# A change to a kernel

A Trainium2 kernel in Tile. Each change is traced through the code before it is run; then its result is given, and at the end why.

## The inputs

From the reference program:

~~~python
D_MODEL = 1024
BATCH = 1
SEQ = 256
DEPTH = 2
GRID_W = 64
NORM_EPS = 1e-6
NA_HEADS = 8
NA_HEAD_DIM = 64
NA_WIDTH = NA_HEADS * NA_HEAD_DIM
NA_KH_MAX = 8
NA_KW = 16
SSD_D_INNER = D_MODEL
SSD_HEAD_DIM = 64
SSD_HEADS = SSD_D_INNER // SSD_HEAD_DIM
SSD_GROUPS = 4
SSD_STATE = 128
SSD_CONV = 4
SSD_CHUNK = 128
SSD_CONV_DIM = SSD_D_INNER + 2 * SSD_GROUPS * SSD_STATE
DT_MIN = 0.001
DT_MAX = 0.1
EVEN_SPLITS = [NA_WIDTH, 2 * NA_WIDTH, 3 * NA_WIDTH,
               3 * NA_WIDTH + SSD_D_INNER,
               3 * NA_WIDTH + SSD_D_INNER + SSD_CONV_DIM]
EVEN_IN_WIDTH = 3 * NA_WIDTH + SSD_D_INNER + SSD_CONV_DIM + 2 * SSD_HEADS
EVEN_MIX_WIDTH = NA_WIDTH + SSD_D_INNER
GQA_HEADS = 16
GQA_KV_HEADS = 4
GQA_HEAD_DIM = 64
GQA_Q_WIDTH = GQA_HEADS * GQA_HEAD_DIM
GQA_KV_WIDTH = GQA_KV_HEADS * GQA_HEAD_DIM
ODD_IN_WIDTH = GQA_Q_WIDTH + 2 * GQA_KV_WIDTH
ROPE_THETA = 10000.0
Q_BLOCK = 128
FFN_HIDDEN = -(-8 * D_MODEL // (3 * 256)) * 256
N_ODD = DEPTH // 2
def setup_inputs(seed=0):
    out = dict(first_inputs(seed))
    for name, value in second_inputs(seed + 1).items():
        if name != "x":
            out[name + "_2"] = value
    return out
def setup_inputs(seed=0):
    import zlib
    import numpy as np
    out = dict(_drawn_inputs(seed))
    spreads = {}
    factors = {'na_q_norm': 8.0,
     'na_k_norm': 8.0,
     'na_rel_bias': 8.0,
     'ssd_conv_b': 4.103,
     'ssd_D': 6.524,
     'ssd_out_norm': 3.158,
     'odd_mix_norm': 8.0,
     'gqa_q_norm': 8.0,
     'gqa_k_norm': 8.0,
     'ffn_norm': 2.9,
     'g_attn_grp_2': 21.872,
     'g_pool_grp_2': 22.448,
     'g_ple_2': 20.202,
     'g_mix_pre_2': 8.0,
     'pool_scale_2': 8.0,
     'g_mix_post_2': 8.0,
     'g_ffn_pre_2': 8.0,
     'g_ffn_post_2': 8.0}
    for name, (base, spread) in spreads.items():
        noise = np.random.default_rng([zlib.crc32(name.encode()), seed]).standard_normal(out[name].shape)
        drawn = base * np.exp(spread * noise) if base else spread * noise
        out[name] = __import__('jax').numpy.asarray(drawn.astype(out[name].dtype))
    for name, factor in factors.items():
        out[name] = (out[name] * factor).astype(out[name].dtype)
    return out
~~~

## The kernel

This version passes the check below. Parts that the changes do not touch are left out, as marked.

~~~python
import math
from contextlib import ExitStack
import concourse.bass as bass
import concourse.tile as tile
from concourse import mybir
from concourse._compat import with_exitstack
F32 = mybir.dt.float32
F32R = mybir.dt.float32r
I32 = mybir.dt.int32
AF = mybir.ActivationFunctionType
ALU = mybir.AluOpType
AX = mybir.AxisListType
PSUM = bass.MemoryType.PSUM
P = 128
D = 1024
T = 256
NT = 2
KD = 8
FF = 2816
FC = 11
FK = 22
EPS = 1e-6
NEG = -1.0e30
PV = {}
# ... lines 25 to 32 left out
NPV = _o
BV = {}
# ... lines 35 to 38 left out
NBV = _o
CV = {}
# ... lines 41 to 47 left out
NCV = _o
@with_exitstack
def model_kernel(ctx, tc, a, out, stop=None):
    nc = tc.nc
    vec, act, pe, gp = nc.vector, nc.scalar, nc.tensor, nc.gpsimd
    cpool = ctx.enter_context(tc.tile_pool(name="cpool", bufs=1))
    wraw = ctx.enter_context(tc.tile_pool(name="wraw", bufs=3))
    wsp = ctx.enter_context(tc.tile_pool(name="wsp", bufs=6))
    sm = ctx.enter_context(tc.tile_pool(name="sm", bufs=2))
    ps = ctx.enter_context(tc.tile_pool(name="ps", bufs=4, space=PSUM))
    x = [cpool.tile([P, D], F32, tag=f"x{t}", name=f"x{t}") for t in range(NT)]
    pv = cpool.tile([P, NPV], F32, tag="pv", name="pv")
    cst = cpool.tile([P, NCV], F32, tag="cst", name="cst")
    bv = cpool.tile([P, NBV], F32, tag="bv", name="bv")
    def pcol(name, i):
        o = PV[name][0] + i
        return pv[:, o:o + 1]
    def cc(name):
        return cst[:, CV[name][0]:CV[name][1]]
    def brow(name):
        return bv[:, BV[name][0]:BV[name][1]]
    ident = cc("ident")
    mhalf = cpool.tile([P, 16], F32, tag="mhalf", name="mhalf")
    gp.memset(mhalf, -0.5)
    def acc_tile(nm):
        return ps.tile([P, 512], F32, tag="acc", name=nm, bufs=4)
    def sc_tile(nm):
        return ps.tile([P, 512], F32, tag="sc", name=nm, bufs=2)
    def tp_tile(nm):
        return ps.tile([P, 512], F32, tag="tp", name=nm, bufs=2)
    def wload(src, k0, kn, nm, cols=512):
        raw = wraw.tile([P, 4, 512], F32, tag="raw", name=f"raw_{nm}_{k0}")
        nc.sync.dma_start(raw[:, 0:kn, 0:cols], src[:, k0:k0 + kn, :])
        res = []
        for i in range(0, kn, 2):
            n = min(2, kn - i)
            wh = wsp.tile([P, 2, 512], F32R, tag="wh", name=f"wh_{nm}_{k0 + i}")
            wl = wsp.tile([P, 2, 512], F32R, tag="wl", name=f"wl_{nm}_{k0 + i}")
            act.copy(wh[:, 0:n, 0:cols], raw[:, i:i + n, 0:cols])
            vec.tensor_tensor(out=wl[:, 0:n, 0:cols], in0=raw[:, i:i + n, 0:cols],
                              in1=wh[:, 0:n, 0:cols].bitcast(F32), op=ALU.subtract)
            for j in range(n):
                res.append((wh[:, j, 0:cols], wl[:, j, 0:cols]))
        return res
    def mm3(acc, x2, w2, start, stop):
        pe.matmul(acc, lhsT=x2[0], rhs=w2[0], start=start, stop=False)
        pe.matmul(acc, lhsT=x2[0], rhs=w2[1], start=False, stop=False)
        pe.matmul(acc, lhsT=x2[1], rhs=w2[0], start=False, stop=stop)
    later = []
    def defer(n, fn):
        later.append([n, fn])
    def tick():
        for e in later:
            e[0] -= 1
        for e in [e for e in later if e[0] <= 0]:
            later.remove(e)
            e[1]()
    def flush():
        while later:
            tick()
    def run(gen, n=None):
        while n is None or n > 0:
            try:
                next(gen)
            except StopIteration:
                return
            if n is not None:
                n -= 1
    def gemm(src, K, xf, done, nm, touter=0, kfirst=0, klast=None, accs=None, cols=512, pre=None):
        klast = K if klast is None else klast
        if accs is None:
            accs = [acc_tile(f"acc_{nm}_{t}") for t in range(NT)]
        pend = []
        for k0 in range(kfirst, klast, 4):
            kn = min(4, klast - k0)
            ws = pre[k0:k0 + kn] if pre is not None else wload(src, k0, kn, nm, cols)
            for i in range(kn):
                k = k0 + i
                if klast == K and k >= K - touter:
                    pend.append((k, ws[i]))
                    continue
                for t in range(NT):
                    mm3(accs[t][:, 0:cols], xf(k, t), ws[i], k == 0, k == K - 1)
                if k == K - 1:
                    for t in range(NT):
                        done(t, accs[t])
                tick()
                yield
        if pend:
            for t in range(NT):
                for k, w in pend:
                    mm3(accs[t][:, 0:cols], xf(k, t), w, k == 0, k == K - 1)
                done(t, accs[t])
                tick()
                yield
    def gp_rms(ss_ap, n, width, nm, r=None):
        ms = sm.tile([P, n], F32, tag="gms", name=f"ms_{nm}", bufs=4)
        if r is None:
            r = sm.tile([P, n], F32, tag="gr", name=f"r_{nm}", bufs=8)
        gp.tensor_scalar(out=ms, in0=ss_ap, scalar1=1.0 / width, scalar2=EPS, op0=ALU.mult, op1=ALU.add)
        gp.tensor_tensor(out=r, in0=ms, in1=mhalf[:, 0:n], op=ALU.pow)
        return r
    def sqsum(src, acc_ap, nm):
        j = sm.tile([P, 512], F32, tag="junk", name=f"junk_{nm}", bufs=1)
        act.activation(j[:, 0:src.shape[-1]], src, AF.Square, accum_out=acc_ap)
    def softplus(v, n, nm):
        nv = sm.tile([P, n], F32, tag="sp0", name=f"sp0_{nm}", bufs=1)
        e = sm.tile([P, n], F32, tag="sp1", name=f"sp1_{nm}", bufs=1)
        z = sm.tile([P, n], F32, tag="sp2", name=f"sp2_{nm}", bufs=1)
        q = sm.tile([P, n], F32, tag="sp3", name=f"sp3_{nm}", bufs=1)
        z2 = sm.tile([P, n], F32, tag="sp4", name=f"sp4_{nm}", bufs=1)
        vec.scalar_tensor_tensor(out=nv, in0=v, scalar=-1.0, in1=v, op0=ALU.mult, op1=ALU.min)
        act.activation(e, nv, AF.Exp)
        vec.tensor_scalar(out=z, in0=e, scalar1=2.0, scalar2=None, op0=ALU.add)
        vec.reciprocal(out=z, in_=z)
        vec.tensor_tensor(out=z, in0=z, in1=e, op=ALU.mult)
        vec.tensor_tensor(out=z2, in0=z, in1=z, op=ALU.mult)
        vec.tensor_scalar(out=q, in0=z2, scalar1=1.0 / 17.0, scalar2=None, op0=ALU.mult)
        for d in (15, 13, 11, 9, 7, 5, 3):
            vec.scalar_tensor_tensor(out=q, in0=q, scalar=1.0 / d, in1=z2, op0=ALU.add, op1=ALU.mult)
        vec.scalar_tensor_tensor(out=q, in0=q, scalar=1.0, in1=z, op0=ALU.add, op1=ALU.mult)
        vec.tensor_scalar(out=z2, in0=v, scalar1=0.0, scalar2=None, op0=ALU.max)
        vec.scalar_tensor_tensor(out=q, in0=q, scalar=2.0, in1=z2, op0=ALU.mult, op1=ALU.add)
        return q
    def split_T(src, t, dst, kbase, gname, g0, nm, n=4):
        tp = tp_tile(f"tp_{nm}")
        for j in range(n):
            pe.transpose(tp[:, j * P:(j + 1) * P], src[:, j * P:(j + 1) * P], ident)
        if gname is None:
            h = dst[0][:, t, kbase:kbase + n, :]
            l = dst[1][:, t, kbase:kbase + n, :]
            tv = tp[:, 0:n * P].rearrange("p (k c) -> p k c", k=n)
            act.copy(h, tv)
            vec.tensor_tensor(out=l, in0=tv, in1=h.bitcast(F32), op=ALU.subtract)
            return
        for j in range(n):
            tv = tp[:, j * P:(j + 1) * P]
            h = dst[0][:, t, kbase + j, :]
            l = dst[1][:, t, kbase + j, :]
            g = pcol(gname, g0 + j)
            act.activation(h, tv, AF.Copy, scale=g)
            vec.scalar_tensor_tensor(out=l, in0=tv, scalar=g, in1=h.bitcast(F32),
                                     op0=ALU.mult, op1=ALU.subtract)
    def xT_alloc(nm):
        return tuple(cpool.tile([P, NT, KD, P], F32R, tag=f"xT{s}", name=f"xT{s}_{nm}") for s in "hl")
    def xT_acc(xT):
        return lambda k, t: (xT[0][:, t, k, :], xT[1][:, t, k, :])
    class Prep:
        def __init__(self, gname, nm):
            self.g, self.nm = gname, nm
            self.xT = xT_alloc(nm)
            self.ss = [sm.tile([P, 2], F32, tag=f"ss{t}", name=f"ss{t}_{nm}") for t in range(NT)]
            self.r = [None, None]
            self.cnt = [0, 0]
        def half(self, n, t):
            xh = x[t][:, n * 512:(n + 1) * 512]
            split_T(xh, t, self.xT, 4 * n, self.g, 4 * n, f"{self.nm}_{n}_{t}")
            sqsum(xh, self.ss[t][:, n:n + 1], f"{self.nm}_{n}_{t}")
            self.cnt[t] += 1
            if self.cnt[t] == 2:
                s = sm.tile([P, 1], F32, tag="sst", name=f"sst_{self.nm}_{t}")
                gp.tensor_tensor(out=s, in0=self.ss[t][:, 0:1], in1=self.ss[t][:, 1:2], op=ALU.add)
                self.r[t] = gp_rms(s, 1, D, f"{self.nm}_{t}")
    def resid(n, t, acc):
        xh = x[t][:, n * 512:(n + 1) * 512]
        vec.tensor_tensor(out=xh, in0=acc, in1=xh, op=ALU.add)
    def ffn_up(pool, src, xT, r, nm, touter0=0):
        hT = []
        for c in range(FC):
            hh = pool.tile([P, NT, 2, P], F32R, tag=f"hh{c}", name=f"hh{c}_{nm}")
            hl = pool.tile([P, NT, 2, P], F32R, tag=f"hl{c}", name=f"hl{c}_{nm}")
            hT.append((hh, hl))
        rh, rc = [], []
        for t in range(NT):
            u = sm.tile([P, 1], F32, tag="rh", name=f"rh_{nm}_{t}", bufs=4)
            v = sm.tile([P, 1], F32, tag="rc", name=f"rc_{nm}_{t}", bufs=4)
            gp.tensor_scalar(out=u, in0=r[t], scalar1=0.5, scalar2=None, op0=ALU.mult)
            gp.tensor_tensor(out=v, in0=u, in1=r[t], op=ALU.mult)
            rh.append(u)
            rc.append(v)
        for c in range(FC):
            hids = [None, None]
            def done(t, acc, c=c, hids=hids):
                th = pool.tile([P, 256], F32, tag="th", name=f"th_{nm}_{c}_{t}", bufs=2)
                tg = pool.tile([P, 256], F32, tag="tg", name=f"tg_{nm}_{c}_{t}", bufs=2)
                hid = pool.tile([P, 256], F32, tag="hid", name=f"hid_{nm}_{c}_{t}", bufs=3)
                act.activation(th, acc[:, 0:256], AF.Tanh, scale=rh[t])
                vec.scalar_tensor_tensor(out=tg, in0=th, scalar=1.0, in1=acc[:, 0:256],
                                         op0=ALU.add, op1=ALU.mult)
                vec.scalar_tensor_tensor(out=hid, in0=acc[:, 256:512], scalar=rc[t], in1=tg,
                                         op0=ALU.mult, op1=ALU.mult)
                hids[t] = hid
                if t == 1:
                    tp = tp_tile(f"tph_{nm}_{c}")
                    tv = tp.rearrange("p (t k c) -> p t k c", t=2, k=2)
                    for tt in range(NT):
                        for j in range(2):
                            pe.transpose(tv[:, tt, j, :], hids[tt][:, j * P:(j + 1) * P], ident)
                    act.copy(hT[c][0], tv)
                    vec.tensor_tensor(out=hT[c][1], in0=tv, in1=hT[c][0].bitcast(F32), op=ALU.subtract)
            run(gemm(src[c], KD, xT_acc(xT), done, f"{nm}u{c}", touter=touter0 if c == 0 else 0))
        return lambda k, t: (hT[k // 2][0][:, t, k % 2, :], hT[k // 2][1][:, t, k % 2, :])
    def attn_unit(pool, nm, qk, nk, bias, vf, oap, after=None):
        KT = nk // P
        n = 2 * KT
        st = {}
        def scores():
            sc = sc_tile(f"sc_{nm}")
            sv = sc[:, 0:2 * nk].rearrange("p (h k) -> p h k", h=2)
            for h in range(2):
                qk(h, sv[:, h, :])
            p = pool.tile([P, 512], F32, tag="sp", name=f"p_{nm}", bufs=3)
            pvw = p[:, 0:2 * nk].rearrange("p (h k) -> p h k", h=2)
            src = sv
            if bias is not None:
                vec.tensor_tensor(out=pvw, in0=sv, in1=bias(), op=ALU.add)
                src = pvw
            mx = sm.tile([P, 2], F32, tag="mx", name=f"mx_{nm}", bufs=4)
            su = sm.tile([P, 2], F32, tag="su", name=f"su_{nm}", bufs=4)
            vec.tensor_reduce(out=mx, in_=src, axis=AX.X, op=ALU.max, negate=True)
            for h in range(2):
                act.activation(pvw[:, h, :], src[:, h, :], AF.Exp, bias=mx[:, h:h + 1],
                               accum_out=su[:, h:h + 1])
            vec.reciprocal(out=su, in_=su)
            st.update(p=p, su=su)
        def transposes():
            tp = tp_tile(f"pt_{nm}")
            for i in range(n):
                pe.transpose(tp[:, i * P:(i + 1) * P], st["p"][:, i * P:(i + 1) * P], ident)
            pT = pool.tile([P, 512], F32, tag="pT", name=f"pT_{nm}", bufs=2)
            act.copy(pT[:, 0:n * P], tp[:, 0:n * P])
            st["pT"] = pT
        def values():
            o = tp_tile(f"o_{nm}")
            ov = o[:, 0:128].rearrange("p (h d) -> p h d", h=2)
            for h in range(2):
                for kt in range(KT):
                    i = h * KT + kt
                    pe.matmul(ov[:, h, :], lhsT=st["pT"][:, i * P:(i + 1) * P], rhs=vf(h, kt),
                              start=kt == 0, stop=kt == KT - 1)
            vec.tensor_tensor(out=oap, in0=ov, in1=st["su"].unsqueeze(2).to_broadcast([P, 2, 64]), op=ALU.mult)
            if after is not None:
                after()
        return scores, transposes, values
    def pipeline(units, dist):
        for slot in range(len(units) + dist[-1]):
            for j, d in enumerate(dist):
                if 0 <= slot - d < len(units):
                    units[slot - d][j]()
            tick()
            yield
    def weave(main, other, plan):
        for n in plan:
            run(main, 1)
            run(other, n)
        run(main)
        run(other)
    with ExitStack() as ph:
        E = ph.enter_context(tc.tile_pool(name="E", bufs=1))
        h0 = cpool.tile([P, KD, T], F32R, tag="xTh", name="h0")
        l0 = cpool.tile([P, KD, T], F32R, tag="xTl", name="l0")
        nc.sync.dma_start(pv, a["pvec"])
        warm = sm.tile([P, 1], F32, tag="warm", name="warm", bufs=1)
        act.activation(warm, mhalf[:, 0:1], AF.Exp)
        xts = [E.tile([P, 4, T], F32, tag="xs", name=f"xt{i}", bufs=2) for i in range(2)]
        ws_q, sqs = [], []
        for i in range(4):
            nc.sync.dma_start(xts[i // 2][:, 2 * (i % 2):2 * (i % 2) + 2], a["xT"][:, 2 * i:2 * i + 2])
            if i == 0:
                ws_q += wload(a["w_qkz"][0], 0, 1, "e0") + wload(a["w_qkz"][0], 1, 1, "e0")
            elif i == 1:
                ws_q += wload(a["w_qkz"][0], 2, 2, "e0")
            for k in (2 * i, 2 * i + 1):
                xt = xts[k // 4][:, k % 4, :]
                g = pcol("g_even", k)
                vec.tensor_scalar(out=h0[:, k, :], in0=xt, scalar1=g, scalar2=None, op0=ALU.mult)
                vec.scalar_tensor_tensor(out=l0[:, k, :], in0=xt, scalar=g,
                                         in1=h0[:, k, :].bitcast(F32), op0=ALU.mult, op1=ALU.subtract)
            sq = E.tile([P, 2, T], F32, tag="q2", name=f"sq{i}", bufs=6)
            act.activation(sq, xts[i // 2][:, 2 * (i % 2):2 * (i % 2) + 2], AF.Square)
            if i > 0:
                gp.tensor_tensor(out=sq, in0=sq, in1=sqs[-1], op=ALU.add)
            sqs.append(sq)
        def x0(k, t):
            return (h0[:, k, t * P:(t + 1) * P], l0[:, k, t * P:(t + 1) * P])
        nc.sync.dma_start(cst[:, 0:256], a["consts"][:, 0:256])
        ws_q += wload(a["w_qkz"][0], 4, 4, "e0")
        rbc = E.tile([P, T], F32, tag="rbc", name="rbc")
        rps = sc_tile("rps")
        r0 = [sm.tile([P, 1], F32, tag=f"r0_{t}", name=f"r0_{t}") for t in range(NT)]
        rh0 = [sm.tile([P, 1], F32, tag=f"rh0_{t}", name=f"rh0_{t}") for t in range(NT)]
        def sum_r():
            for t in range(NT):
                for i in range(2):
                    pe.matmul(rps[:, T + t:T + t + 1], lhsT=sqs[-1][:, i, t * P:(t + 1) * P], rhs=cc("ones")[:, 0:1],
                              start=i == 0, stop=i == 1)
            ss = sm.tile([P, 2], F32, tag="ss0", name="ss_in")
            act.copy(ss, rps[:, T:T + 2])
            for t in range(NT):
                gp_rms(ss[:, t:t + 1], 1, D, f"in{t}", r0[t])
                gp.tensor_scalar(out=rh0[t], in0=r0[t], scalar1=0.5, scalar2=None, op0=ALU.mult)
        defer(7, sum_r)
        def bcast_r():
            for t in range(NT):
                dg = E.tile([P, P], F32, tag="cy", name=f"dg{t}", bufs=2)
                vec.tensor_scalar(out=dg, in0=ident, scalar1=r0[t], scalar2=None, op0=ALU.mult)
                pe.matmul(rps[:, t * P:(t + 1) * P], lhsT=cc("ones"), rhs=dg, start=True, stop=True)
            act.copy(rbc, rps[:, 0:T])
        defer(8, bcast_r)
        cw = sm.tile([P, 64], F32, tag="cw", name="cw", bufs=1)
        cb = sm.tile([P, 16], F32, tag="cb", name="cb", bufs=1)
        gp.tensor_scalar(out=cw, in0=pv[:, PV["conv_w"][0]:PV["conv_w"][1]], scalar1=0.5, scalar2=None, op0=ALU.mult)
        gp.tensor_scalar(out=cb, in0=pv[:, PV["conv_b"][0]:PV["conv_b"][1]], scalar1=0.5, scalar2=None, op0=ALU.mult)
        xpads = []
        for i in range(3):
            xp = E.tile([P, 260], F32, tag=f"xp{i}", name=f"xp{i}")
            gp.memset(xp[:, 0:2], 0.0)
            gp.memset(xp[:, 258:260], 0.0)
            xpads.append(xp)
        bc = [E.tile([P, 2, T], F32, tag="bc", name=f"bc{i}", bufs=4) for i in range(4)]
        xs = [E.tile([P, D], F32, tag="xs", name=f"xs{t}", bufs=2) for t in range(NT)]
        def xbc_chunk(c):
            accs = [acc_tile(f"xbc{c}_{j}") for j in range(4)]
            for k0 in range(0, KD, 4):
                ws = wload(a["w_xbc"][c], k0, 4, f"xbc{c}")
                for i in range(4):
                    k = k0 + i
                    wh, wl = ws[i]
                    for j in range(4):
                        cs = slice(j * P, (j + 1) * P)
                        d = accs[j][:, 0:T]
                        pe.matmul(d, lhsT=wh[:, cs], rhs=h0[:, k, :], start=k == 0, stop=False)
                        pe.matmul(d, lhsT=wh[:, cs], rhs=l0[:, k, :], start=False, stop=False)
                        pe.matmul(d, lhsT=wl[:, cs], rhs=h0[:, k, :], start=False, stop=k == KD - 1)
                    if k < KD - 1:
                        tick()
                        yield
            sT = []
            for j in range(4):
                ch = c * 4 + j
                xp = xpads[j % 3]
                vec.tensor_tensor(out=xp[:, 2:258], in0=accs[j][:, 0:T], in1=rbc, op=ALU.mult)
                y = E.tile([P, T], F32, tag="cy", name=f"cy{ch}", bufs=2)
                act.activation(y, xp[:, 0:T], AF.Identity, scale=cw[:, ch:ch + 1], bias=cb[:, ch:ch + 1])
                for k in range(1, 4):
                    vec.scalar_tensor_tensor(out=y, in0=xp[:, k:k + T], scalar=cw[:, k * 16 + ch:k * 16 + ch + 1],
                                             in1=y, op0=ALU.mult, op1=ALU.add)
                th = E.tile([P, T], F32, tag="cth", name=f"cth{ch}", bufs=2)
                act.activation(th, y, AF.Tanh)
                if c >= 2:
                    dst = bc[(c - 2) * 2 + j // 2][:, j % 2, :]
                else:
                    dst = E.tile([P, T], F32, tag="xsT", name=f"xsT{ch}", bufs=4)
                    sT.append(dst)
                vec.scalar_tensor_tensor(out=dst, in0=th, scalar=1.0, in1=y, op0=ALU.add, op1=ALU.mult)
            if c < 2:
                for t in range(NT):
                    tp = tp_tile(f"txs{c}_{t}")
                    for j in range(4):
                        pe.transpose(tp[:, j * P:(j + 1) * P], sT[j][:, t * P:(t + 1) * P], ident)
                    act.copy(xs[t][:, c * 512:(c + 1) * 512], tp)
            tick()
            yield
        qkv = [[E.tile([P, 512], F32, tag="q2", name=f"qkv{c}_{t}", bufs=6) for t in range(NT)] for c in range(3)]
        def done_qk(c):
            def done(t, acc):
                s = qkv[c][t]
                act.activation(s, acc, AF.Copy, scale=r0[t])
                j = E.tile([P, 512], F32, tag="sp", name=f"qj{c}_{t}", bufs=3)
                act.activation(j, s, AF.Square)
                s8 = sm.tile([P, 8], F32, tag="s8", name=f"s8_{c}_{t}")
                vec.tensor_reduce(out=s8, in_=j.rearrange("p (h d) -> p h d", h=8), axis=AX.X, op=ALU.add)
                r8 = gp_rms(s8, 8, 64, f"qk{c}_{t}")
                sv = s.rearrange("p (h d) -> p h d", h=8)
                gp.tensor_tensor(out=sv, in0=sv, in1=r8.unsqueeze(2).to_broadcast([P, 8, 64]), op=ALU.mult)
            return done
        dv = sm.tile([P, NT, 2, 16], F32, tag="dv", name="dv", bufs=1)
        def done_v(i):
            def done(t, acc):
                act.activation(qkv[2][t][:, i * 256:(i + 1) * 256], acc[:, 0:256], AF.Copy, scale=r0[t])
                vec.scalar_tensor_tensor(out=dv[:, t, i, :], in0=acc[:, 256:272], scalar=r0[t],
                                         in1=brow("dt_bias")[:, i * 16:(i + 1) * 16], op0=ALU.mult, op1=ALU.add)
            return done
        qkT = []
        gq8 = sm.tile([P, 1], F32, tag="gq8", name="gq8", bufs=1)
        gp.tensor_scalar(out=gq8, in0=pcol("na_q", 0), scalar1=0.125, scalar2=None, op0=ALU.mult)
        def qk_T(c):
            halves = []
            for i in range(2):
                qt = E.tile([P, 2, T], F32, tag="y2", name=f"qkT{c}_{i}", bufs=4)
                tp = tp_tile(f"tqk{c}_{i}")
                tv = tp.rearrange("p (j t c) -> p j t c", j=2, t=2)
                for t in range(NT):
                    for j in range(2):
                        pe.transpose(tv[:, j, t, :], qkv[c][t][:, (2 * i + j) * P:(2 * i + j + 1) * P], ident)
                act.activation(qt, tp.rearrange("p (j s) -> p j s", j=2), AF.Copy,
                               scale=gq8 if c == 0 else pcol("na_k", 0))
                halves.append(qt)
            qkT.append(halves)
        run(gemm(a["w_qkz"][0], KD, x0, done_qk(0), "e0", pre=ws_q))
        xg = xbc_chunk(2)
        run(xg, 1)
        nc.sync.dma_start(bv, a["bvec"].partition_broadcast(P))
        nc.sync.dma_start(cst[:, 256:NCV], a["consts"][:, 256:NCV])
        for t in range(NT):
            nc.sync.dma_start(x[t], a["x"][t])
        run(xg)
        run(gemm(a["w_qkz"][1], KD, x0, done_qk(1), "e1"))
        qk_T(0)
        run(xbc_chunk(3))
        run(gemm(a["w_vdt"][0], KD, x0, done_v(0), "ev0", cols=272))
        run(gemm(a["w_vdt"][1], KD, x0, done_v(1), "ev1", cols=272))
        qk_T(1)
        dtv = softplus(dv.rearrange("p t d h -> p (t d h)"), NT * 32, "dt").rearrange("p (t d h) -> p t d h", t=2, d=2)
        eA = sm.tile([P, 32], F32, tag="eA", name="eA", bufs=1)
        act.activation(eA, brow("A_log"), AF.Exp)
        av = sm.tile([P, NT, 2, 16], F32, tag="av", name="av", bufs=1)
        for t in range(NT):
            vec.scalar_tensor_tensor(out=av[:, t], in0=dtv[:, t], scalar=-1.0,
                                     in1=eA.rearrange("p (d h) -> p d h", d=2), op0=ALU.mult, op1=ALU.mult)
        cps = sc_tile("cps")
        for i, (m, t, d) in enumerate((("up", 1, 0), ("sgt", 0, 0), ("lo", 0, 1), ("slt", 1, 1))):
            pe.matmul(cps[:, i * 16:(i + 1) * 16], lhsT=cc(m), rhs=av[:, t, d, :], start=True, stop=True)
        eac = sm.tile([P, 4, 16], F32, tag="eac", name="eac", bufs=1)
        act.activation(eac, cps[:, 0:64].rearrange("p (i h) -> p i h", i=4), AF.Exp)
        ea = {1: eac[:, 0, :], 0: eac[:, 2, :]}
        wde = sm.tile([P, 2, 16], F32, tag="wde", name="wde", bufs=1)
        vec.tensor_tensor(out=wde[:, 0, :], in0=eac[:, 1, :], in1=dtv[:, 0, 0, :], op=ALU.mult)
        vec.tensor_tensor(out=wde[:, 1, :], in0=eac[:, 3, :], in1=dtv[:, 1, 1, :], op=ALU.mult)
        nao = [E.tile([P, 512], F32, tag=f"nao{t}", name=f"nao{t}") for t in range(NT)]
        mA = tuple(E.tile([P, NT, 4, P], F32R, tag=f"mA{s}", name=f"mA{s}") for s in "hl")
        def na_unit(t, pr):
            i, e = pr // 2, pr % 2
            def bias():
                b = E.tile([P, 2, T], F32, tag="am", name=f"nab{t}_{pr}", bufs=4)
                nc.sync.dma_start(b, a["na_bias"][t, pr])
                gp.tensor_tensor(out=b, in0=b, in1=cc("namask").unsqueeze(1).to_broadcast([P, 2, T]), op=ALU.add)
                return b
            def qk(h, acc):
                s = slice(e * 64, (e + 1) * 64)
                pe.matmul(acc, lhsT=qkT[0][i][s, h, t * P:(t + 1) * P], rhs=qkT[1][i][s, h, :], start=True, stop=True)
            return attn_unit(E, f"na{t}_{pr}", qk, T, bias,
                             lambda h, kt: qkv[2][kt].rearrange("p (j e d) -> p j e d", e=2, d=64)[:, 2 * i + h, e, :],
                             nao[t].rearrange("p (j e d) -> p j e d", e=2, d=64)[:, 2 * i:2 * i + 2, e, :],
                             after=(lambda: split_T(nao[t], t, mA, 0, None, 0, f"nao{t}")) if pr == 3 else None)
        na = pipeline([na_unit(t, pr) for t in range(NT) for pr in range(4)], (0, 2, 3))
        xg = xbc_chunk(0)
        run(xg, 4)
        weave(na, xg, [1, 1, 1, 1])
        run(xbc_chunk(1))
        cbd = E.tile([P, NT, 4, P], F32, tag="cb3", name="cbd", bufs=3)
        cbo = E.tile([P, NT, 4, P], F32, tag="cb3", name="cbo", bufs=3)
        for s in range(NT):
            for gp2 in range(2):
                sc = sc_tile(f"cb_{s}_{gp2}")
                sv = sc.rearrange("p (g l) -> p g l", g=2)
                for gi in range(2):
                    pe.matmul(sv[:, gi, :], lhsT=bc[gp2][:, gi, s * P:(s + 1) * P], rhs=bc[2 + gp2][:, gi, :],
                              start=True, stop=True)
                gs = slice(2 * gp2, 2 * gp2 + 2)
                act.copy(cbd[:, s, gs, :], sv[:, :, s * P:(s + 1) * P])
                act.copy(cbo[:, s, gs, :], sv[:, :, (1 - s) * P:(2 - s) * P])
        ysb, ops, mB = {}, {}, []
        def ssd_unit(t, g):
            hf, gi = g // 2, g % 2
            hs = slice(8 * hf, 8 * hf + 8)
            cs = slice(512 * hf, 512 * hf + 512)
            so = 1 - t
            g4 = slice(4 * g, 4 * g + 4)
            st = {}
            def decays():
                sc = tp_tile(f"seg{t}_{g}")
                for d in range(2):
                    am = E.tile([P, 4, P], F32, tag="am", name=f"am{t}_{g}_{d}", bufs=4)
                    gp.tensor_tensor(out=am, in0=cc("up" if d == 0 else "lo").unsqueeze(1).to_broadcast([P, 4, P]),
                                     in1=av[:, t, d, g4].unsqueeze(2).to_broadcast([P, 4, P]), op=ALU.mult)
                    pe.matmul(sc, lhsT=cc("sgt" if d == 0 else "slt"), rhs=am.rearrange("p h l -> p (h l)"),
                              start=d == 0, stop=d == 1)
                dw = E.tile([P, 4, P], F32, tag="q2", name=f"dw{t}_{g}", bufs=6)
                gp.tensor_tensor(out=dw, in0=cc("lo").unsqueeze(1).to_broadcast([P, 4, P]),
                                 in1=dtv[:, t, 1, g4].unsqueeze(2).to_broadcast([P, 4, P]), op=ALU.mult)
                for h in range(4):
                    vec.scalar_tensor_tensor(out=dw[:, h, :], in0=cc("up"),
                                             scalar=dtv[:, t, 0, 4 * g + h:4 * g + h + 1],
                                             in1=dw[:, h, :], op0=ALU.mult, op1=ALU.add)
                m = E.tile([P, 4, P], F32, tag="sp", name=f"m{t}_{g}", bufs=3)
                act.activation(m, sc.rearrange("p (h l) -> p h l", h=4), AF.Exp)
                vec.tensor_tensor(out=m, in0=m, in1=dw, op=ALU.mult)
                vec.tensor_tensor(out=m, in0=m, in1=cbd[:, t, g, :].unsqueeze(1).to_broadcast([P, 4, P]), op=ALU.mult)
                if gi == 0:
                    we = E.tile([P, 8, 64], F32, tag="q2", name=f"xe_{t}_{hf}", bufs=6)
                    gp.tensor_tensor(out=we, in0=xs[so][:, cs].rearrange("p (h d) -> p h d", h=8),
                                     in1=wde[:, so, hs].unsqueeze(2).to_broadcast([P, 8, 64]), op=ALU.mult)
                    xD = E.tile([P, 8, 64], F32, tag="bc", name=f"xD_{t}_{hf}", bufs=4)
                    gp.tensor_tensor(out=xD, in0=xs[t][:, cs].rearrange("p (h d) -> p h d", h=8),
                                     in1=brow("D")[:, hs].unsqueeze(2).to_broadcast([P, 8, 64]), op=ALU.mult)
                    ops[t, hf] = (we, xD)
                st["m"] = m
            def products():
                if gi == 0:
                    ysb[t, hf] = (sc_tile(f"yp_{t}_{hf}"), sc_tile(f"op_{t}_{hf}"))
                yp, op = ysb[t, hf]
                we, xD = ops[t, hf]
                for h in range(4):
                    hh = 4 * gi + h
                    c0 = 512 * hf + hh * 64
                    pe.matmul(yp[:, hh * 64:(hh + 1) * 64], lhsT=st["m"][:, h, :], rhs=xs[t][:, c0:c0 + 64],
                              start=True, stop=True)
                pe.matmul(op[:, gi * 256:(gi + 1) * 256], lhsT=cbo[:, so, g, :],
                          rhs=we[:, 4 * gi:4 * gi + 4, :].rearrange("p h d -> p (h d)"), start=True, stop=True)
                if gi == 1:
                    y = E.tile([P, 8, 64], F32, tag="y2", name=f"y_{t}_{hf}", bufs=4)
                    vec.tensor_tensor(out=y, in0=op.rearrange("p (h d) -> p h d", h=8),
                                      in1=ea[t][:, hs].unsqueeze(2).to_broadcast([P, 8, 64]), op=ALU.mult)
                    vec.tensor_tensor(out=y, in0=yp.rearrange("p (h d) -> p h d", h=8), in1=y, op=ALU.add)
                    vec.tensor_tensor(out=y, in0=y, in1=xD, op=ALU.add)
                    ysb[t, hf] = y.rearrange("p h d -> p (h d)")
                    gate(t, hf)
            return decays, products
        zg = {}
        def done_z(c):
            def done(t, acc):
                zh = E.tile([P, 512], F32, tag="bc", name=f"zh{c}_{t}", bufs=4)
                tz = E.tile([P, 512], F32, tag="pT", name=f"tz{c}_{t}", bufs=2)
                act.activation(zh, acc, AF.Copy, scale=rh0[t])
                act.activation(tz, acc, AF.Tanh, scale=rh0[t])
                vec.scalar_tensor_tensor(out=zh, in0=tz, scalar=1.0, in1=zh, op0=ALU.add, op1=ALU.mult)
                zg[t, c] = zh
                gate(t, c)
            return done
        def gate(t, c):
            if (t, c) not in zg or isinstance(ysb.get((t, c), ()), tuple):
                return
            y = ysb[t, c]
            vec.tensor_tensor(out=y, in0=y, in1=zg[t, c], op=ALU.mult)
            s2 = sm.tile([P, 2], F32, tag="s2", name=f"s2_{c}_{t}")
            for i in range(2):
                sqsum(y[:, i * 256:(i + 1) * 256], s2[:, i:i + 1], f"g{c}_{t}_{i}")
            r2 = gp_rms(s2, 2, 256, f"g{c}_{t}")
            defer(2, lambda: gate2(y, r2, t, c))
        def gate2(y, r2, t, c):
            for i in range(2):
                vec.tensor_scalar(out=y[:, i * 256:(i + 1) * 256], in0=y[:, i * 256:(i + 1) * 256],
                                  scalar1=r2[:, i:i + 1], scalar2=None, op0=ALU.mult)
            if len(mB) == c:
                mB.append((E.tile([P, NT, 4, P], F32R, tag="mBh0", name=f"mBh{c}") if c == 0 else
                           E.tile([P, NT, 4, P], F32R, tag="xs", name=f"mBh{c}", bufs=2),
                           E.tile([P, NT, 4, P], F32R, tag="cb3", name=f"mBl{c}", bufs=3)))
            split_T(y, t, mB[c], 0, "g_ssd", 4 * c, f"y{c}_{t}")
        ssd = pipeline([ssd_unit(t, g) for t, g in ((0, 0), (0, 1), (1, 0), (1, 1), (0, 2), (0, 3), (1, 2), (1, 3))],
                       (0, 2))
        def zgen():
            for c in range(2):
                yield from gemm(a["w_qkz"][2 + c], KD, x0, done_z(c), f"z{c}")
        weave(ssd, zgen(), [2] * 8)
        mixs = [mA, mB[0], mB[1]]
        def mixf(k, t):
            m = mixs[k // 4]
            return (m[0][:, t, k % 4, :], m[1][:, t, k % 4, :])
        prep = Prep("g_ffn0", "f0")
        accs = [[acc_tile(f"eo{n}_{t}") for t in range(NT)] for n in range(2)]
        for k0, k1 in ((0, 4), (4, 8), (8, 12)):
            for n in range(2):
                def done(t, acc, n=n):
                    resid(n, t, acc)
                    prep.half(n, t)
                run(gemm(a["w_out_e"][n], 12, mixf, done, f"eo{n}", kfirst=k0, klast=k1, accs=accs[n]))
    def dump():
        for t in range(NT):
            nc.sync.dma_start(out[t], x[t])
    if stop == 1:
        return dump()
    def w2_plain(src, hf, gname, nm):
        prep = Prep(gname, nm)
        for n in range(2):
            def done(t, acc, n=n):
                resid(n, t, acc)
                prep.half(n, t)
            run(gemm(src[n], FK, hf, done, f"{nm}d{n}"))
        return prep
    with tc.tile_pool(name="F0", bufs=1) as F:
        hf = ffn_up(F, a["w13_0"], prep.xT, prep.r, "fa")
        prep = w2_plain(a["w2_0"], hf, "g_odd", "od")
    if stop == 2:
        return dump()
    with tc.tile_pool(name="O", bufs=1) as O:
        tabs = {}
        for nm in ("gq", "gk"):
            g = brow(nm)
            if nm == "gq":
                gs = O.tile([P, 64], F32, tag="gs", name="gs")
                gp.tensor_scalar(out=gs, in0=g, scalar1=0.125, scalar2=None, op0=ALU.mult)
                g = gs
            C = O.tile([P, NT, 64], F32, tag=f"C{nm}", name=f"C{nm}")
            S = O.tile([P, NT, 64], F32, tag=f"S{nm}", name=f"S{nm}")
# ... lines 643 to 649 left out
        def rope(src, nh, t, tab, nm):
            C, S = tabs[tab]
            j = O.tile([P, 512], F32, tag="rj", name=f"rj_{nm}", bufs=1)
            jv = j[:, 0:nh * 64].rearrange("p (h d) -> p h d", h=nh)
            act.activation(jv, src, AF.Square)
            s8 = sm.tile([P, nh], F32, tag="s8", name=f"s8_{nm}")
            vec.tensor_reduce(out=s8, in_=jv, axis=AX.X, op=ALU.add)
            r8 = gp_rms(s8, nh, 64, nm)
            q = O.tile([P, 512], F32, tag="rq", name=f"rq_{nm}", bufs=2)
            qv = q[:, 0:nh * 64].rearrange("p (h d) -> p h d", h=nh)
            tm = O.tile([P, 512], F32, tag="rt", name=f"rt_{nm}", bufs=2)
# ... lines 661 to 666 left out
        kS = [O.tile([P, 4, T], F32R, tag=f"k{s}", name=f"k{s}") for s in "hl"]
# ... lines 668 to 670 left out
        def done_kv(t, acc):
            ks = O.tile([P, 512], F32, tag="q2", name=f"kv{t}", bufs=4)
            act.activation(ks, acc, AF.Copy, scale=rr[t])
            vv[t] = ks
            kd = O.tile([P, 4, 2, 64], F32, tag="kd", name=f"kd{t}", bufs=2)
            q, qv, tv, r8 = rope(ks[:, 0:256].rearrange("p (h d) -> p h d", h=4), 4, t, "gk", f"k{t}")
            def mid():
                vec.tensor_tensor(out=qv, in0=qv, in1=tv, op=ALU.add)
                for e in range(2):
                    vec.tensor_tensor(out=kd[:, :, e, :], in0=qv, in1=r8, op=ALU.mult)
                defer(1, fin)
            def fin():
                tp = tp_tile(f"tk{t}")
                for g in range(4):
                    pe.transpose(tp[:, g * P:(g + 1) * P], kd[:, g, :, :].rearrange("p e d -> p (e d)"), ident)
                tv = tp.rearrange("p (g s) -> p g s", g=4)
                kh, kl = (k[:, :, t * P:(t + 1) * P] for k in kS)
                act.copy(kh, tv)
                vec.tensor_tensor(out=kl, in0=tv, in1=kh.bitcast(F32), op=ALU.subtract)
            defer(3, mid)
        qS = [[O.tile([P, NT, 4, P], F32R, tag=f"qS{c}{e}", name=f"qS{c}{e}") for e in range(2)] for c in range(2)]
        def done_q(c):
            def done(t, acc):
                qs = O.tile([P, 512], F32, tag="q2", name=f"q{c}_{t}", bufs=4)
                act.activation(qs, acc, AF.Copy, scale=rr[t])
                q, qv, tv, r8 = rope(qs.rearrange("p (h d) -> p h d", h=8), 8, t, "gq", f"q{c}_{t}")
                def mid():
                    vec.tensor_tensor(out=qv, in0=qv, in1=tv, op=ALU.add)
                    vec.tensor_tensor(out=qv, in0=qv, in1=r8, op=ALU.mult)
                    defer(1, fin)
                def fin():
                    tp = tp_tile(f"tq{c}_{t}")
                    for j in range(4):
                        pe.transpose(tp[:, j * P:(j + 1) * P], q[:, j * P:(j + 1) * P], ident)
                    tv = tp.rearrange("p (j s) -> p j s", j=4)
                    for e in range(2):
                        hi, lo = slice(e * 64, e * 64 + 64), slice(64 - e * 64, 128 - e * 64)
                        act.copy(qS[c][e][hi, t], tv[hi])
                        vec.tensor_tensor(out=qS[c][e][lo, t], in0=tv[hi], in1=qS[c][e][hi, t].bitcast(F32),
                                          op=ALU.subtract)
                defer(3 + t, mid)
            return done
        ot = [O.tile([P, D], F32, tag=f"ot{t}", name=f"ot{t}") for t in range(NT)]
        mo = tuple(O.tile([P, NT, KD, P], F32R, tag=f"mo{s}", name=f"mo{s}") for s in "hl")
        def ga_unit(c, t, pr):
            i, e = pr // 2, pr % 2
            def qk(h, acc):
                for j in range(2):
                    pe.matmul(acc, lhsT=qS[c][e][:, t, 2 * (i % 2) + h, :], rhs=kS[j][:, i, :], start=j == 0, stop=j == 1)
            return attn_unit(O, f"ga{t}_{pr}", qk, T, None,
                             lambda h, kt: vv[kt][:, 256 + i * 64:256 + (i + 1) * 64],
                             ot[t].rearrange("p (j e d) -> p j e d", e=2, d=64)[:, 2 * i:2 * i + 2, e, :],
                             after=(lambda: split_T(ot[t][:, c * 512:(c + 1) * 512], t, mo, 4 * c, None, 0,
                                                    f"ot{c}_{t}")) if pr % 4 == 3 else None)
        prep = Prep("g_ffn1", "f1")
        accs = [[acc_tile(f"oo{n}_{t}") for t in range(NT)] for n in range(2)]
        def ogen(k0):
            for n in range(2):
                def done(t, acc, n=n):
                    resid(n, t, acc)
                    prep.half(n, t)
                yield from gemm(a["w_out_o"][n], KD, xT_acc(mo), done, f"oo{n}", kfirst=k0, klast=k0 + 4, accs=accs[n])
# ... lines 733 to 746 left out
    with tc.tile_pool(name="F1", bufs=1) as F:
# ... lines 748 to 751 left out
    LP = ctx.enter_context(tc.tile_pool(name="LP", bufs=1))
    eg = [LP.tile([P, D], F32, tag=f"eg{t}", name=f"eg{t}") for t in range(NT)]
    class Post:
        def __init__(self, gb, nxt, nm):
            self.gb, self.nxt, self.nm = gb, nxt, nm
            self.ss = [sm.tile([P, 2], F32, tag=f"ps{t}", name=f"ps{t}_{nm}") for t in range(NT)]
            self.tm = {}
        def half(self, n, t, acc):
            sqsum(acc, self.ss[t][:, n:n + 1], f"{self.nm}_{n}_{t}")
            tm = LP.tile([P, 512], F32, tag="ptm", name=f"ptm_{self.nm}_{n}_{t}", bufs=4)
            vec.tensor_tensor(out=tm, in0=acc, in1=self.gb[:, n * 512:(n + 1) * 512], op=ALU.mult)
            self.tm[n, t] = tm
            if (0, t) in self.tm and (1, t) in self.tm:
                s = sm.tile([P, 1], F32, tag="sst", name=f"sst_{self.nm}_{t}")
# ... lines 766 to 771 left out
    gpl = LP.tile([P, D], F32, tag="gpl", name="gpl")
    nc.sync.dma_start(gpl, a["g_ple"].partition_broadcast(P))
    ess = [sm.tile([P, 2], F32, tag=f"es{t}", name=f"ess{t}", bufs=1) for t in range(NT)]
    def ppgen():
        pw = wload(a["pT"], 0, 2, "pT", 256)
        for n in range(2):
            def done(t, acc, n=n):
                sqsum(acc, ess[t][:, n:n + 1], f"e{n}_{t}")
                vec.tensor_tensor(out=eg[t][:, n * 512:(n + 1) * 512], in0=acc,
                                  in1=gpl[:, n * 512:(n + 1) * 512], op=ALU.mult)
            yield from gemm(a["w_pleproj"][n], 2, lambda k, t: tuple(w[:, t * P:(t + 1) * P] for w in pw[k]),
                            done, f"pp{n}")
        for t in range(NT):
            s = sm.tile([P, 1], F32, tag="sst", name=f"sse{t}")
# ... lines 786 to 788 left out
    gmp = LP.tile([P, D], F32, tag="gpost", name="gmp", bufs=1)
    nc.sync.dma_start(gmp, a["g_mix_post"].partition_broadcast(P))
    with tc.tile_pool(name="S", bufs=1) as S:
        psc = S.tile([P, 512], F32, tag="psc", name="psc")
        nc.sync.dma_start(psc, a["pool_scale"].partition_broadcast(P))
        band = S.tile([P, 4, 384], F32, tag="band", name="band")
        nc.sync.dma_start(band, a["band"])
        wpl = S.tile([P, 4, P], F32, tag="wpl", name="wpl")
# ... lines 797 to 800 left out
        for t in range(NT):
            v = sm.tile([P, 1], F32, tag="rc", name=f"r8_{t}", bufs=4)
            gp.tensor_scalar(out=v, in0=rr[t], scalar1=0.125, scalar2=None, op0=ALU.mult)
            r8.append(v)
        qa = [S.tile([P, 8, 66], F32, tag=f"qa{t}", name=f"qa{t}") for t in range(NT)]
        ka = [S.tile([P, 8, 66], F32, tag=f"ka{t}", name=f"ka{t}") for t in range(NT)]
        qaT = S.tile([P, 8, T], F32, tag="qaT", name="qaT")
        kaT = S.tile([P, 8, T], F32, tag="kaT", name="kaT")
        vs = [S.tile([P, 512], F32, tag=f"vs{t}", name=f"vs{t}") for t in range(NT)]
        fv = sm.tile([P, NT, 8], F32, tag="fv", name="fv", bufs=1)
        def done_qf(i):
            def done(t, acc):
                act.activation(qa[t][:, 4 * i:4 * i + 4, 0:64], acc[:, 0:256].rearrange("p (h d) -> p h d", h=4),
                               AF.Copy, scale=rr[t])
                vec.scalar_tensor_tensor(out=fv[:, t, 4 * i:4 * i + 4], in0=acc[:, 256:260], scalar=rr[t],
                                         in1=brow("b_f")[:, 4 * i:4 * i + 4], op0=ALU.mult, op1=ALU.add)
            return done
        def aug_T(c, t):
            aug, dT = (qa, qaT) if c == 0 else (ka, kaT)
            for i in range(2):
                tp = tp_tile(f"ta{c}_{t}_{i}")
                for j in range(4):
                    pe.transpose(tp[0:66, j * P:(j + 1) * P], aug[t][:, 4 * i + j, :], ident)
                act.copy(dT[0:66, 4 * i:4 * i + 4, t * P:(t + 1) * P],
                         tp[0:66, :].rearrange("p (j s) -> p j s", j=4))
        run(gemm(a["w_qf"][0], KD, xf, done_qf(0), "sq0", cols=260))
        run(gemm(a["w_qf"][1], KD, xf, done_qf(1), "sq1", cols=260))
        fn = sm.tile([P, NT * 8], F32, tag="fn", name="fn", bufs=1)
# ... lines 829 to 840 left out
        def done_k(t, acc):
            act.activation(ka[t][:, :, 0:64], acc.rearrange("p (h d) -> p h d", h=8), AF.Copy, scale=r8[t])
            aug_T(1, t)
# ... lines 844 to 846 left out
        us = [S.tile([P, 512], F32, tag=f"us{t}", name=f"us{t}") for t in range(NT)]
        run(gemm(a["w_kvu"][2], KD, xf, lambda t, acc: act.activation(us[t], acc, AF.Copy, scale=rr[t]), "su"))
        at = [S.tile([P, 512], F32, tag=f"qa{t}", name=f"at{t}") for t in range(NT)]
        m2 = [tuple(S.tile([P, NT, 4, P], F32R, tag=f"m2{s}{i}", name=f"m2{s}{i}") for s in "hl") for i in range(2)]
        def grp_norm(buf, t, i, gname, nm):
            s1 = sm.tile([P, 1], F32, tag="sst", name=f"s1_{nm}")
            sqsum(buf, s1, nm)
            r = gp_rms(s1, 1, 512, nm)
            def fin():
                vec.tensor_scalar(out=buf, in0=buf, scalar1=r, scalar2=None, op0=ALU.mult)
                split_T(buf, t, m2[i], 0, gname, 0, nm)
            defer(2, fin)
        yT = S.tile([P, 4, T], F32, tag="yT", name="yT")
        for i in range(2):
# ... lines 861 to 876 left out
        def fa_unit(t, pr):
            nk = (t + 1) * P
            def qk(h, acc):
                hd = 2 * pr + h
                pe.matmul(acc, lhsT=qaT[0:66, hd, t * P:(t + 1) * P], rhs=kaT[0:66, hd, 0:nk], start=True, stop=True)
            return attn_unit(S, f"fa{t}_{pr}", qk, nk,
                             lambda: cc("causal")[:, T - nk:T].unsqueeze(1).to_broadcast([P, 2, nk]),
                             lambda h, kt: vs[kt][:, (2 * pr + h) * 64:(2 * pr + h + 1) * 64],
                             at[t][:, pr * P:(pr + 1) * P].rearrange("p (h d) -> p h d", h=2),
                             after=(lambda: grp_norm(at[t], t, 0, "g_agrp", f"at{t}")) if pr == 3 else None)
# ... lines 887 to 889 left out
        def pool_first(k, t):
            m = m2[1 - k // 4]
            return (m[0][:, t, k % 4, :], m[1][:, t, k % 4, :])
        def sogen():
            for n in range(2):
                yield from gemm(a["w_out2"][n], KD, pool_first, None, f"so{n}", kfirst=0, klast=4, accs=accs[n])
# ... lines 896 to 902 left out
        flush()
        wlast = [wload(a["w_out2"][n], 4, 4, f"so{n}_a") for n in range(2)]
        for t in range(NT):
            for n in range(2):
# ... lines 907 to 910 left out
    gfp = LP.tile([P, D], F32, tag="gpost", name="gfp", bufs=1)
    nc.sync.dma_start(gfp, a["g_ffn_post"].partition_broadcast(P))
    with tc.tile_pool(name="F2", bufs=1) as F:
        hf = ffn_up(F, a["w_gu2"], prep.xT, prep.r, "fc", touter0=8)
        xTl = xT_alloc("pg")
        def nxt(m, t):
            split_T(x[t][:, m * 512:(m + 1) * 512], t, xTl, 4 * m, None, 0, f"pg{m}_{t}")
            xh = x[t][:, m * 512:(m + 1) * 512]
            vec.tensor_tensor(out=xh, in0=xh, in1=eg[t][:, m * 512:(m + 1) * 512], op=ALU.add)
# ... lines 920 to 922 left out
    with tc.tile_pool(name="G", bufs=1) as G:
        for n in range(2):
            def done(t, acc, n=n):
                w = 512 if n == 0 else 256
                for c in range(0, 512, w):
                    cs = slice(n * 512 + c, n * 512 + c + w)
                    th = G.tile([P, 512], F32, tag="gth", name=f"gth{n}_{t}_{c}", bufs=3)[:, 0:w]
                    act.activation(th, acc[:, c:c + w], AF.Tanh, scale=0.5)
                    vec.tensor_tensor(out=th, in0=th, in1=eg[t][:, cs], op=ALU.mult)
                    vec.tensor_tensor(out=th, in0=th, in1=x[t][:, cs], op=ALU.add)
                    nc.sync.dma_start(out[t][:, cs], th)
            run(gemm(a["w_plegate"][n], KD, xT_acc(xTl), done, f"pg{n}", touter=8 if n == 0 else 4))
def _layout(inputs):
# ... lines 936 to 940 left out
    def chunks(w, n=512):
        K, N = w.shape
        return ca(w.reshape(K // P, P, N // n, n).transpose(2, 1, 0, 3))
    def pairs(g, u):
        K, N = g.shape
        gu = np.stack([g.reshape(K // P, P, N // 256, 256), u.reshape(K // P, P, N // 256, 256)], axis=3)
        return ca(gu.transpose(2, 1, 0, 3, 4).reshape(N // 256, P, K // P, 512))
    def pvec(v):
        return v.reshape(-1, P).T
# ... lines 950 to 966 left out
    namask = np.tile(np.where(inwin, 0.0, NEG), (2, 4))
# ... lines 968 to 972 left out
    sin = np.repeat(np.sin(ang), 2, axis=1) * np.tile([-1.0, 1.0], 32)
# ... lines 974 to 990 left out
    w = i["even_w_in"][0]
    o["w_qkz"] = chunks(np.concatenate([w[:, 0:1024], w[:, 1536:2560]], axis=1))
    o["w_vdt"] = chunks(np.concatenate([w[:, 1024:1280], w[:, 4608:4624], w[:, 1280:1536], w[:, 4624:]], axis=1), 272)
    o["w_xbc"] = chunks(w[:, 2560:4608])
# ... lines 995 to 1018 left out
def kernel(**inputs):
# ... lines 1020 to 1026 left out
    for name, arr in _layout(inputs).items():
        arrays[f"in_{name}_dram"] = arr
        args[name] = nc.dram_tensor(f"in_{name}_dram", arr.shape, _mybir.dt.from_np(arr.dtype),
                                    kind="ExternalInput").ap()
    res = nc.dram_tensor("out_0_dram", (NT, P, D), F32, kind="ExternalOutput").ap()
# ... lines 1032 to 1036 left out
~~~

## The check

Each version is built for the chip and then run in the instruction-level simulator with its race detector on. The run must end, and the outputs must be finite and agree with the reference within bounds. A version can fail by a data race, a semaphore race, a deadlock, NaN or inf, wrong values, a read of memory that it has not written, or a refusal by the build. The simulator fills memory that was never written with NaN and refuses most reads of bytes that still belong to an earlier tile. Tile gives a tile its slot at its first write; tiles of one tag take their slots in the order in which the code first writes them, while other ready work may be reordered; a deadlock over slots is found when the kernel is built.

## Change 1, to the kernel above

~~~diff
--- before.py
+++ after.py
@@ -331,7 +331,7 @@
         def x0(k, t):
             return (h0[:, k, t * P:(t + 1) * P], l0[:, k, t * P:(t + 1) * P])
         nc.sync.dma_start(cst[:, 0:256], a["consts"][:, 0:256])
-        ws_q += wload(a["w_qkz"][0], 4, 4, "e0")
+        ws_q += wload(a["w_qkz"][0], 4, 2, "e0") + wload(a["w_qkz"][0], 6, 2, "e0")
         rbc = E.tile([P, T], F32, tag="rbc", name="rbc")
         rps = sc_tile("rps")
         r0 = [sm.tile([P, 1], F32, tag=f"r0_{t}", name=f"r0_{t}") for t in range(NT)]
@@ -346,14 +346,14 @@
             for t in range(NT):
                 gp_rms(ss[:, t:t + 1], 1, D, f"in{t}", r0[t])
                 gp.tensor_scalar(out=rh0[t], in0=r0[t], scalar1=0.5, scalar2=None, op0=ALU.mult)
-        defer(7, sum_r)
+        defer(9, sum_r)
         def bcast_r():
             for t in range(NT):
                 dg = E.tile([P, P], F32, tag="cy", name=f"dg{t}", bufs=2)
                 vec.tensor_scalar(out=dg, in0=ident, scalar1=r0[t], scalar2=None, op0=ALU.mult)
                 pe.matmul(rps[:, t * P:(t + 1) * P], lhsT=cc("ones"), rhs=dg, start=True, stop=True)
             act.copy(rbc, rps[:, 0:T])
-        defer(8, bcast_r)
+        defer(11, bcast_r)
         cw = sm.tile([P, 64], F32, tag="cw", name="cw", bufs=1)
         cb = sm.tile([P, 16], F32, tag="cb", name="cb", bufs=1)
         gp.tensor_scalar(out=cw, in0=pv[:, PV["conv_w"][0]:PV["conv_w"][1]], scalar1=0.5, scalar2=None, op0=ALU.mult)
~~~

### Trace

1. The diff, hunk by hunk.
 - Hunk 1: one `wload(a["w_qkz"][0], 4, 4, "e0")` becomes two loads of two k-tiles (4-5 and 6-7). It touches tag `raw` (3 slots), tags `wh` and `wl` (6 slots each), and the list `ws_q`.
 - Hunk 2a: `defer(7, sum_r)` becomes `defer(9, sum_r)`. It moves the writes of `rps[:, 256:258]`, `ss0`, `r0[t]`, `rh0[t]`.
 - Hunk 2b: `defer(8, bcast_r)` becomes `defer(11, bcast_r)`. It moves the reads of `r0[t]` and `ident`, and the writes of tag `cy`, `rps[:, 0:256]` and `rbc`.

2. Hunk 1, list and shapes. The list length was 1+1+2+4 = 8; it is now 1+1+2+2+2 = 8, in k order. `pre[k0:k0 + kn]` takes 0:4 and 4:8, so entry k is still k-tile k. Each new DMA fills `raw[:, 0:2, 0:512]` from `src[:, 4:6, :]` or `src[:, 6:8, :]`, 2 x 512 on both sides. In `wload`, i = 0 only, n = 2, so only filled halves are copied. Shapes close.

3. Hunk 1, slots. Could the preload exhaust `wh`, since its matmuls come only in the later `gemm`? First writes of `wh` before: 1+1+1+2 = 5; now 1+1+1+1+1 = 5, under 6. `raw` goes from 4 first writes to 5 over 3 slots: raw 4 reuses the slot of raw 1, and raw 5 that of raw 2. The readers of raw 1 and raw 2 are their own `act.copy` and `vec.tensor_tensor`, already emitted and dependent on nothing later. No cycle over slots.

4. Hunk 2a, counting ticks. `later` is empty before these defers, and nothing between them and `run(gemm(a["w_qkz"][0], KD, x0, done_qk(0), "e0", pre=ws_q))` calls `tick()`; `wload`, the memsets, `qk_T`'s definition and the tile declarations do not. In that gemm, K = 8 and touter = 0. Trip k = 0: two `mm3`, then tick 1. Trip k = 3: tick 4. Trip k = 6: tick 7. Trip k = 7: `mm3`, then `if k == K - 1: for t in range(NT): done(t, accs[t])`, and only then tick 8.

5. Who writes `r0[t]` before its first read? The old count of 7 reaches zero at tick 7, at the end of trip k = 6, so `sum_r` was emitted just ahead of `done` in trip k = 7. That is consistent with the passing code. With 9, the entry holds 2 after tick 7 and `done_qk(0)` is called with `sum_r` not yet emitted.

6. What `done_qk(0)` reads: `act.activation(s, acc, AF.Copy, scale=r0[t])`. The operand is a [128,1] pointer scale. The only writer of `r0[t]` is `gp_rms(ss[:, t:t + 1], 1, D, f"in{t}", r0[t])`, through `gp.tensor_tensor(out=r, ...)`, inside `sum_r`. `r0_0` and `r0_1` are declared by `sm.tile` and have no memset. Could the scheduler still place the writer first? Dependencies follow the order in which accesses are traced; a read traced first has no producer to wait for, and the later write would be ordered after it. The read is therefore of bytes that nothing has written, for both t = 0 and t = 1. Moreover the tile gets its slot at its first write, which has not happened.

7. Where `sum_r` now lands. Tick 8 leaves 1. `run(xg, 1)` of `xbc_chunk(2)` does trip k = 0 and tick 9, which emits `sum_r`. This is after both `done_qk(0)` calls, with no alternative path through `flush()`.

8. Hunk 2b. `bcast_r` with 11 fires at tick 11, trip k = 2 of the same chunk. `rbc` is first read after trip k = 7, in `out=xp[:, 2:258], in0=accs[j][:, 0:T], in1=rbc`, so it is written in time. `r0` comes at tick 9, and `ident` and `ones` lie in `cst[:, 0:256]` or later columns whose offsets are in left-out lines; the later firing only moves those reads further back. `dg` takes `cy` before `cy8` and `cy9` do. This place closes.

9. Other moved lifetimes. `sqs[-1]` is tag `q2`, 6 slots: sq0..sq3 plus `qkv0_0` and `qkv0_1` fill exactly six. `qkv1_0` needs sq0's slot, in gemm e1, after `sum_r`; no slot waits on the moved read. `rps` holds one of two `sc` slots, and the next `sc` tile written is `cps`, much later. `rh0` is read only in `done_z`. These close.

10. Weighing. The reload split and the `rbc` shift hold. The read of `r0[t]` in `done_qk(0)` ahead of its only writer is certain on every schedule. NaN from the fill would be its consequence in `qkv[0]`, but the unwritten read is met first, whether the tile has no slot yet or holds unwritten bytes. The forecast is a failure as a read of never-written memory.

Verdict before the run: it reads memory that it has not written, or goes out of bounds (chance of passing: 2 in 100).

### Result

The version read memory that it had not written, or went out of bounds.

~~~text
RuntimeError: Attempt to read data for sbuf tensor r0_0_151 (id: 37) accessed memory that's uninitialized
~~~

## Trying a fix

Steps 4 to 6 already found this fault: the message's `r0_0` is `r0[t]` for t = 0, read by `done_qk(0)` before `defer(9, sum_r)` fires. `sum_r` has to fire by tick 7, since tick 8 follows `done`; only that count is the fault.

~~~diff
--- before.py
+++ after.py
@@ -347,5 +347,5 @@
                 gp_rms(ss[:, t:t + 1], 1, D, f"in{t}", r0[t])
                 gp.tensor_scalar(out=rh0[t], in0=r0[t], scalar1=0.5, scalar2=None, op0=ALU.mult)
-        defer(9, sum_r)
+        defer(7, sum_r)
         def bcast_r():
             for t in range(NT):
~~~

Tick 7 ends trip k = 6, so `sum_r` writes both `r0[t]` before `done_qk(0)` reads them. The split load stays, with five `wh` writes over six slots and `raw` slots freed by already traced readers. `defer(11, bcast_r)` fires in trip k = 2 of `xbc_chunk(2)`, before `rbc` is read after k = 7; `cy` and `rps` keep their order. A second fault hidden by the first is the small remaining risk. Chance of passing: 96 in 100.

The patched version passed the check.

The pass confirms that firing `sum_r` at tick 7 cures the fault, in the simulator only, since the patched version was not run on a chip. The patch gives up the later place of `sum_r`. The split load and `defer(11, bcast_r)` stay; they passed together. By the code's order, a count below 7 for `sum_r` would also put the write before the read.

## Why change 1 failed

The deciding rule comes from the code: a deferred function whose result `done` reads in a full gemm with K = 8 and `touter` = 0, with no `tick()` between the `defer` and that gemm, needs a count of at most 7, because `done` runs before the last trip's own `tick()`. Before the change, the count of 7 met that limit exactly.

A chip would be harmed too, by the code: the scale would be whatever bytes the slot held. The later RMS normalisation in `done_qk` would largely cancel a moderate positive scale, but not a zero, negative or NaN one. This is not run.

The trace in hindsight. The forecast was right, by the true cause. Steps 4 to 7 decided it. Step 8 left open the column offsets of `ones` and `ident`, which stand in left-out lines. The pass of the starting kernel settles them: it reads `ones` at tick 7 and `ident` at tick 8, before the code issues the load of `cst[:, 256:NCV]`, so both lie in the first 256 columns. Step 9 is false where it says that no slot waits on the moved read: `sum_r` reads sq3, so the slot of sq3 is released only after it, and a later `q2` tile takes that slot (by turn `qkv2_1`, in gemm ev0). That write comes after `sum_r` in the code with a count of 9 as well, so there is no cycle and the closing holds. Step 10 left open whether the tile would have no slot or unwritten bytes; the message says that the memory was uninitialized, so its bytes were unwritten. The patched version keeps the reload split and `defer(11, bcast_r)`, so its pass bears out the closings of hunk 1 and of the `rbc` shift, taken together.

To carry over. When a deferral count changes, count the `tick()` calls before the first reader of what the deferred function writes, noting whether `done` comes before or after the tick of its own trip.
